# A change to a kernel

A Trainium2 kernel in raw Bass. Each change is traced through the code before it is run; then its result is given, and at the end why.

## The inputs

From the reference program:

~~~python
D_MODEL = 1024
BATCH = 1
SEQ = 512
DEPTH = 2
CHUNK = 64
Q_BLOCK = 128
N_MEM = 256
EPS = 1e-6
DA_HEADS = 4
DA_DIM = 64
DA_VDIM = 2 * DA_DIM
SB_HEADS = 4
SB_DIM = 64
MLA_HEADS = 4
MLA_NOPE = 64
MLA_ROPE = 32
MLA_V = 64
MLA_Q_RANK = 256
MLA_KV_RANK = 128
ROPE_THETA = 10000.0
NUM_BUCKETS = 32
MAX_DISTANCE = 128
MEM_HEADS = 4
MEM_DIM = 64
D_FF = 4 * D_MODEL
MIX_WIDTH = DA_HEADS * DA_VDIM + SB_HEADS * SB_DIM + MLA_HEADS * MLA_V
IN_SIZES = (DA_HEADS * 2 * DA_DIM, DA_HEADS * 2 * DA_DIM, DA_HEADS * DA_VDIM,
            SB_HEADS * SB_DIM, SB_HEADS * SB_DIM, SB_HEADS * SB_DIM,
            MLA_Q_RANK, MLA_KV_RANK, MLA_ROPE)
IN_COLS = sum(IN_SIZES)
HEAD_DIM = 64
N_MIXERS = 2
A_Q_HEADS = 16
A_KV_HEADS = 4
A_HALF_WINDOW = 128
B_GROUPS = ((128, 1), (512, 4), (2048, 16))
B_Q_HEADS = 8
B_KV_HEADS = 2
D_FF_2 = -(-8 * D_MODEL // (3 * 256)) * 256
A_QKV = (A_Q_HEADS + 2 * A_KV_HEADS) * HEAD_DIM
A_OUT = A_Q_HEADS * HEAD_DIM
N_B_LAYERS = DEPTH // 2
def setup_inputs(seed=0):
    out = dict(first_inputs(seed))
    for name, value in second_inputs(seed + 1).items():
        if name != "x":
            out[name + "_2"] = value
    return out
def setup_inputs(seed=0):
    import zlib
    import numpy as np
    out = dict(_drawn_inputs(seed))
    spreads = {}
    factors = {'mix_norm_g': 3.663,
     'da_q_norm_g': 8.0,
     'da_k_norm_g': 8.0,
     'da_subln_g': 8.0,
     'sb_out_g': 7.999,
     'mla_cq_norm_g': 8.0,
     'mla_ckv_norm_g': 6.316,
     'mla_q_norm_g': 8.0,
     'mla_k_norm_g': 8.0,
     'mla_out_g': 8.0,
     'memx_norm_g': 8.0,
     'mem_norm_g': 8.0,
     'mem_q_norm_g': 8.0,
     'mem_k_norm_g': 8.0,
     'ffn_norm_g': 3.57,
     'norm_mix_2': 6.577,
     'norm_ffn_2': 3.848,
     'a_sink_2': 8.0}
    for name, (base, spread) in spreads.items():
        noise = np.random.default_rng([zlib.crc32(name.encode()), seed]).standard_normal(out[name].shape)
        drawn = base * np.exp(spread * noise) if base else spread * noise
        out[name] = jnp.asarray(drawn.astype(out[name].dtype))
    for name, factor in factors.items():
        out[name] = (out[name] * factor).astype(out[name].dtype)
    return out
~~~

## The kernel

This version passes the check below. Parts that the changes do not touch are left out, as marked.

~~~python
import math
from contextlib import ExitStack
import numpy as np
import concourse.bass as bass
from concourse import mybir
F32 = mybir.dt.float32
F32R = mybir.dt.float32r
ACT = mybir.ActivationFunctionType
ALU = mybir.AluOpType
AX = mybir.AxisListType
P = 128
D = 1024
# ... lines 13 to 15 left out
LAYERS = 2
# ... lines 17 to 21 left out
HD = 64
# ... lines 23 to 44 left out
G_IN, G_UQ, G_OUT, G_MQ, G_MO, G_FF = 3, 25, 32, 40, 42, 50
# ... lines 46 to 49 left out
F_LAYER = F_MIX + 8 * FF_CHUNKS
# ... lines 51 to 62 left out
BANKS = 4
# ... lines 64 to 81 left out
(K_DAQ, K_DAK, K_SBO, K_MLAO, K_MEMQ, K_MEMK, K_SUBLN, K_CKV, K_CQ0, K_CQ1, K_MLAQ, K_MLAK,
 K_ROPEQ, K_ROPEK) = range(14)
KINDS = 12
# ... lines 85 to 175 left out
        self.g_tile = sem("g_tile")
        self.g_evac = sem("g_evac")
# ... lines 178 to 220 left out
class Mix:
    def __init__(self, sem):
# ... lines 223 to 228 left out
        self.sq = sem("mx_sq")
# ... lines 230 to 234 left out
        self.rope = sem("mx_rope")
# ... lines 236 to 291 left out
class Raw:
    def __init__(self, sem):
        self.hi = sem("raw_hi")
        self.lo = sem("raw_lo")
        self.sq = sem("raw_sq")
        self.sum = sem("raw_sum")
        self.rs = sem("raw_rs")
class HeadNorm:
    def __init__(self, sem, kind, turn):
        self.turn = turn
        self.sq = sem(kind + "_sq")
# ... lines 303 to 324 left out
def build(nc, t, out):
    with ExitStack() as ctx:
# ... lines 327 to 332 left out
        HF = nc.alloc_sbuf_tensor_at("HF", [P, 2 * KT, S], F32, offset=h_at)
# ... lines 334 to 337 left out
        PROJ = sb("PROJ", [P, 18, S])
# ... lines 339 to 351 left out
        PTS = sb("PTS", [P, 2, S])
# ... lines 353 to 363 left out
        PC = sb("PC", [P, KINDS + 2, LAYERS, 1])
# ... lines 365 to 373 left out
        PS = ctx.enter_context(nc.psum_tensor("PS", [P, 8, S], F32))
# ... lines 375 to 380 left out
        mix = Mix(sem)
# ... lines 382 to 391 left out
        inv_h, inv_l = INV[:, 0, :], INV[:, 1, :]
        sums_lhs = lambda x, whole: C[:, (C_WHOLE if whole else C_HALF) - 2 * x:(C_WHOLE if whole else C_HALF) - 2 * x + 32]
        q_nope, q_rope, k_rope = PROJ[:, 4:6, :], PROJ[:, 6, :], PROJ[:, 7, :]
        k_nope = ARENA[:, 0:1024].rearrange("p (t n) -> p t n", t=2)
        roots = lambda n: ARENA[:, 1024 + P * (n % 2):1024 + P * (n % 2) + P]
        eps_l = ARENA[:, 1536:1792].rearrange("p (t i c) -> p t i c", t=2, i=QT)
        cq_lo = ATTR[:, 1536:2560].rearrange("p (t n) -> p t n", t=2)
        sq_kv = RS[:, 1, :]
        sq_cq = SQ
        sq_ya = PTS[:, 0, :], PTS[:, 1, :], RS[:, 0, :], HF[:, 7, :]
        sq_ml = [PTS[:, 0, :], PTS[:, 1, :]] + [HF[:, 13, :], HF[:, 14, :], HF[:, 15, :], HF[:, 5, :]]
        kv_root = SM[:, 0:QT]
        def mem_half(L, lo, k):
            if L:
                return MEMTR[:, k, :] if lo else ATTR[:, N_MEM * k:N_MEM * k + N_MEM]
            return U[:, lo, k // 4, k // 2 % 2, 256 * (k % 2):256 * (k % 2) + 256]
        sq_memk = RS[:, 1, :].rearrange("p (j n) -> p j n", j=2)
        memk_root = RS[0:HD, 0, P:2 * P]
        mem_q = ARENA[:, 0:1024].rearrange("p (t n) -> p t n", t=2)
        sq_memq = RS
        end_sum = RS[:, 1, :]
        end_rs = SM[:, 0:QT]
        SU_X = 2 + MT + 1
        mem_root = ARENA[:, 1024:1024 + P]
        mem_rs = MB[:, 0:16].rearrange("p (i h) -> p i h", i=QT)
        mem_nm = lambda u: MB[:, 16 + 2 * (u % 2):18 + 2 * (u % 2)]
        mem_l = lambda u: MB[:, 20 + 2 * (u % 2):22 + 2 * (u % 2)]
        mem_rl = lambda u: MB[:, 24 + 2 * (u % 2):26 + 2 * (u % 2)]
        mem_p = lambda u, hh: ATT[:, 512 * (u % 2) + N_MEM * hh:512 * (u % 2) + N_MEM * hh + N_MEM]
        dav = VV[:, 0:2048].rearrange("p (i c) -> p i c", i=QT)
# ... lines 422 to 428 stand in the diff
        ml_lsum = lambda u, hh: SM[:, 8 + 2 * u + hh:9 + 2 * u + hh]
        ml_p = lambda u, hh: ATT[:, 1024 * (u % 2) + S * hh:1024 * (u % 2) + S * hh + S]
        ml_pt = lambda u, hh: (SQ if u % 2 else PTS)[:, hh, :]
        av = VV[:, 0:1024].rearrange("p (i c) -> p i c", i=QT)
        bv0 = VV[:, 0:512].rearrange("p (i c) -> p i c", i=QT)
        bv12 = VV[:, 512:1536].rearrange("p (i c) -> p i c", i=DIL)
        h32 = PS[:, BANKS:BANKS + 3, :]
        pa1 = PA[:, 0:64].rearrange("p (k l t o) -> p k l t o", k=4, l=LAYERS, o=1)
        G_MIX, G_MEMX, G_MEM, G_FFN = range(4)
        pa2 = PA[:, 64:96].rearrange("p (k l t) -> p k l t", k=2, l=2)
        pafin = PA[:, 96:104]
        ada_panel = lambda g: PROJ[:, 4 * g:4 * g + 4, :].rearrange("p a n -> p (a n)")
        ada_row = RS[:, 0, :]
        ada_rows = PTS[:, 0, 0:P]
        def ada_pair(h, k):
            return PROJ[:, 8 * (h % 2):8 * (h % 2) + 8, :].rearrange("p a n -> p (a n)").rearrange("p (g x) -> p g x", g=2)[:, :, 256 * k:256 * k + 256]
        def da_steps(u):
            return range(5 * u, 5 * u + 5) if u < 12 else range(60, 66) if u == 12 else range(10 * u - 64, 10 * u - 54)
        def da_dense(u):
            return [x // 8 if x < 64 else 4 + x // 16 for x in da_steps(u) if (x % 8 == 7 if x < 64 else x % 16 == 15)]
        squares = SQ[:, 0, :], SQ[:, 1, :], PTS[:, 0, :], PTS[:, 1, :]
        squares_all = squares + tuple(HF[:, i, :] for i in range(4))
        memf = MEMT[:, :, :].rearrange("p a n -> p (a n)")
        def by_residue(x):
            return x.rearrange("p (j a) -> p a j", a=DIL)
        mods = MOD[:, :].rearrange("p (l c) -> p l c", l=2)
        dbf = DB[:, :, :].rearrange("p a n -> p (a n)")
        nsl_a = C[:, C_SLA:C_SLA + A_Q].rearrange("p (h o) -> p h o", o=1)
        projf = PROJ[:, :, :].rearrange("p a n -> p (a n)")
# ... lines 458 to 654 left out
        def _(pool):
# ... lines 656 to 658 left out
            def split(at):
# ... lines 660 to 663 left out
                pool.tensor_scalar(WH[b][:, :], RAW[b][:, :], 1.0, 1.0, ALU.mult, ALU.mult).then_inc(s.split_hi, 1)
                pool.wait_ge(s.split_hi, at + 1)
                pool.tensor_tensor(WL[b][:, :], RAW[b][:, :], WH[b][:, :].bitcast(F32), ALU.subtract).then_inc(s.split_done, 1)
            def split_part(at, q, x):
                b, c = at % 2, slice(512 * q, 512 * q + 512)
                if q == 0:
                    pool.wait_ge(raw_ready[b], 16 * loads(at))
                    pool.wait_ge(s.panels_begun, at + 2)
                    apart(pool)
                pool.tensor_scalar(WH[b][:, c], RAW[b][:, c], 1.0, 1.0, ALU.mult, ALU.mult).then_inc(s.part_hi, 1)
                pool.wait_ge(s.part_hi, x + 1)
                pool.tensor_tensor(WL[b][:, c], RAW[b][:, c], WH[b][:, c].bitcast(F32), ALU.subtract).then_inc(s.part_lo, 1)
                if q == 3:
                    pool.sem_inc(s.split_hi, 1)
                    pool.wait_ge(s.part_lo, x + 1)
                    pool.sem_inc(s.split_done, 1)
            def memory_split(i):
                y, gain = MEMT[:, i, :], pa1[:, G_MEM, 1, i, :]
                pool.tensor_scalar(mem_half(1, 0, i), y, gain, 1.0, ALU.mult, ALU.mult).then_inc(s.m_hi, 1)
                pool.wait_ge(s.m_hi, KT + 2 * i + 1)
                pool.tensor_scalar(y, y, gain, 1.0, ALU.mult, ALU.mult).then_inc(s.m_hi, 1)
                pool.wait_ge(s.m_hi, KT + 2 * i + 2)
                pool.tensor_tensor(mem_half(1, 1, i), y, mem_half(1, 0, i).bitcast(F32), ALU.subtract).then_inc(s.m_lo, 1)
            for L in range(LAYERS):
                pb = L * PN_LAYER
                for n in range(PN_IN + 8):
                    split(pb + n)
                for n in range(PN_IN + 8, PN_OUT):
                    for q in range(4):
                        split_part(pb + n, q, 16 * L + 4 * (n - PN_IN - 8) + q)
# ... lines 694 to 699 stand in the diff
                for n in range(PN_OUT + 1, PN_LAYER):
                    split(pb + n)
                    i = (n - PN_FF) // 2 - 1
                    if L == 0 and (n - PN_FF) % 2 and 0 <= i < KT:
                        memory_split(i)
            for at in range(PN_A, PN_A + 2):
                split(at)
            pool.wait_ge(s.dist_in, 16)
            for h in range(A_Q):
                pool.tensor_scalar(win_bias(h), near, nsl_a[:, h, :], None, ALU.mult).then_inc(wa.bias, 1)
                if h in (1, 7):
                    split(PN_A + 2 + h // 7)
            pool.wait_ge(s.nsink, 1)
            for p in range(WIN_PAIRS + 1):
                if p < WIN_PAIRS:
                    if p >= 3:
                        pool.wait_ge(wa.pt, 2 * (p - 2))
                    pool.tensor_copy(win_sinks(p), NSINK[:, 2 * (p // QT):2 * (p // QT) + 2, :]).then_inc(wa.sink, 1)
                if p in win_parts:
                    x = win_parts.index(p)
                    split_part(PN_A + 4 + x // 4, x % 4, 16 * LAYERS + x)
            for at in range(PN_A + 9, PN_ALL):
                split(at)
        @block.tensor
        def _(pe):
            mm = pe.matmul
            def begin(at):
                pe.wait_ge(s.split_done, at + 3)
            def panel_t(b, at, tiles, g, bank0=0, n=S, tile_sem=None, evac=None, act=None, between=None):
# ... lines 729 to 805 left out
            def head_sums(a, count, q, last, width=lambda x: S, rows=P, whole=lambda x: False):
                for g in range(4):
                    pe.wait_ge(a.sq, count + 4 * q + g + 1)
# ... lines 809 to 909 left out
            for L in range(LAYERS):
# ... lines 911 to 1022 left out
                    ins.then_inc(da.pt, 1)
                def pv(u):
                    h, i = divmod(u, QT)
                    pe.wait_ge(da.pc, L * 16 + (u + 1))
                    if i == 0 and h:
                        pe.wait_ge(da.y, L * DA_HEADS + h)
                    for c in range(i + 1):
                        ins = mm(PS[:, 5, P * i:P * i + P], dav[:, c, h * P:h * P + P], PTS[:, u % 2, c * P:c * P + P],
                                 start=c == 0, stop=c == i)
                    if i == QT - 1:
                        ins.then_inc(da.o, 1)
                dense, n_units = dense_steps(), DA_HEADS * QT
                for u in range(n_units + 2):
                    steps = da_steps(u) if u < n_units else ()
                    if u < n_units:
                        scores(u)
                    for x in steps[:len(steps) // 2]:
                        next(dense)
                    if u >= 2:
                        pt(u - 2)
                    for x in steps[len(steps) // 2:]:
                        next(dense)
                    if u >= 2:
                        pv(u - 2)
                pe.drain().then_inc(s.left_pe, 1)
                enter(pe, st + 2)
                fb, tn, gu = L * F_LAYER, L * 5, gb + G_UQ
                emptied = lambda n: fb + BANKS + n + 1
                def feed(n):
                    pe.wait_ge(s.f_evac, fb + n + (4 if n == 22 else 3))
# ... lines 1053 to 1059 stand in the diff
                def token_spread(bank, n, row, wide=HD):
                    for c in range(QT):
                        for x in range(P // wide):
                            a = 32 * c + row + x
                            ins = mm(bank[wide * x:wide * x + wide, P * c:P * c + P], ident[:, a:a + 1].to_broadcast([P, wide]), roots(n),
                                     start=True, stop=True)
                    ins.then_inc(s.f_tile, 1)
                for c in range(QT):
                    ins = mm(PS[:, 5, c:c + 1], sq_kv[:, P * c:P * c + P], ones[:, 0:1], start=True, stop=True)
                ins.then_inc(mix.kv_ss, 1)
                b = (pb + PN_UQ) % 2
                begin(pb + PN_UQ)
                def up(n, ks, hi, lo, col):
                    bank = PS[:, n % BANKS, :]
                    pe.wait_ge(s.g_evac, gu + n + 1)
                    for k in range(ks):
                        c = slice(col + 384 * k, col + 384 * k + P)
                        ins = mm(bank, WL[b][:, c], hi(k), start=k == 0, stop=False)
                        if n == 0 and k == 0:
                            ins.then_inc(s.panels_begun, 1)
# ... lines 1080 to 1105 stand in the diff
                    for x, (hh, j) in enumerate(order):
                        r = slice(HD * hh, HD * hh + HD)
                        if x == 5:
                            pe.wait_ge(mix.z2, it + 1)
                        ins = mm(ZP(hh, j), PROJ[r, 10 + tp, P * j:P * j + P], PROJ[r, 8 + tp, P * j:S], start=x < 5, stop=False,
                                 skip_group_check=True)
                        if x == 0:
                            ins.then_inc(mix.z2, 1)
                    for hh, j in order:
                        ins = mm(ZP(hh, j)[:, 0:P], ident_r, sbneg_r, start=False, stop=False, skip_group_check=True)
                    ins.then_inc(mix.z, 1)
                def sb_rest(tp, hh):
                    it = L * 2 + tp
                    if hh == 0 and tp == 0:
                        keep_on(5, 10)
                    elif hh == 0:
                        pe.wait_ge(s.f_evac, fb + OUT_FEED[6] + 3)
                        keep_on(6 + OUT_FEED[6] % 2, 10)
                    pe.wait_ge(mix.sp, it * 8 + hh + 1)
                    for j in (0, 1, 3):
                        mm(ZP(hh, j), ntri, SP(hh, j), start=False, stop=j == QT - 1, skip_group_check=True)
                    if hh:
                        pe.wait_ge(mix.a, it * 2 + 1)
                    else:
                        pe.wait_ge(mix.sp, it * 8 + 2)
                    mm(ZP(hh, 2), ntri, SP(hh, 2), start=False, stop=False, skip_group_check=True)
                    mm(ZP(hh, 2)[:, P:2 * P], nones, SP(hh, 3), start=False, stop=True, skip_group_check=True)
                    for j in range(2):
                        mm(ZP(hh, j)[:, P:2 * P], nones, SP(hh, j + 1)[:, 0:P], start=False, stop=False, skip_group_check=True)
                    last, *both = sb_later(hh)
# ... lines 1136 to 1141 left out
                def sb_values(tp):
                    it = L * 2 + tp
                    pe.wait_ge(mix.a, it * 2 + 2)
                    if tp:
                        pe.wait_ge(mix.y, L * 4 + 1)
                    for j in range(QT):
                        for hh in range(2):
                            v0 = P * tp + HD * hh
                            ins = mm(PS[HD * hh:HD * hh + HD, 5, P * j:S], sbv[:, j, v0:v0 + HD], SP(hh, j), start=j == 0, stop=j == QT - 1)
                    ins.then_inc(mix.o, 1)
                def out_steps():
                    for i in range(KT):
# ... lines 1154 to 1157 left out
                        bank = feed(OUT_FEED[i])
# ... lines 1159 to 1173 left out
                pe.wait_ge(s.g_evac, gu + 7 + BANKS)
                pe.wait_ge(mix.rt, tn + TN_YA + 1)
                sb_scores(0)
                pe.wait_ge(mix.rope, L * 2 + 2)
                for x, y in enumerate((q_rope, k_rope)):
                    mm(feed(5 + x), ROT[:, :], y, start=True, stop=True).then_inc(s.f_tile, 1)
                quart = lambda x: C[:, C_QUART - 4 * x:C_QUART - 4 * x + 32]
                token_sums(TN_ML, 5, [(sums_lhs(0, False), sq_ml[0]), (sums_lhs(1, False), sq_ml[1]), (quart(0), sq_ml[2]),
                                      (quart(1), sq_ml[3]), (sums_lhs(2, False), sq_ml[4]), (sums_lhs(3, False), sq_ml[5]),
# ... lines 1183 to 1185 left out
                for x in range(4):
                    token_spread(feed(10 + x), TN_ML, 2 * x)
                for x in range(2):
                    token_spread(feed(14 + x), TN_ML, 4 * x, MLA_ROPE)
# ... lines 1190 to 1199 left out
                def scores(u):
# ... lines 1201 to 1207 left out
                    for hh in range(2):
                        r = slice(HD * hh, HD * hh + HD)
                        mm(ml_s(u, hh)[:, 0:n], q_nope[r, t, P * i:P * i + P], k_nope[r, t, 0:n], start=True, stop=False)
                    for hh in range(2):
                        r = slice(MLA_ROPE * (2 * t + hh), MLA_ROPE * (2 * t + hh) + MLA_ROPE)
                        mm(ml_s(u, hh)[:, 0:n], q_rope[r, P * i:P * i + P], k_rope[r, 0:n], start=False, stop=False)
# ... lines 1214 to 1225 left out
                def pv(u):
# ... lines 1227 to 1231 left out
                    for c in range(i + 1):
                        for hh in range(2):
                            v0 = P * t + HD * hh
                            ins = mm(PS[HD * hh:HD * hh + HD, 4 + t, P * i:P * i + P], mlv[:, c, v0:v0 + HD],
# ... lines 1236 to 1250 left out
                for u in range(2 * QT):
                    if u + 2 < 2 * QT:
                        scores(u + 2)
                    if u in (2, 3):
                        pe.wait_ge(mix.r, tn + TN_YB + 1)
                        token_spread(feed(19 + u), TN_YB, 2 * (u - 2))
# ... lines 1257 to 1283 left out
                token_spread(feed(23), TN_YC, 0)
# ... lines 1285 to 1290 left out
                token_spread(feed(24), TN_YC + 1, 0)
# ... lines 1292 to 1302 left out
                for k in range(KT):
# ... lines 1304 to 1313 left out
                    pe.wait_ge(raw.sq, L * 16 + k + 1)
# ... lines 1315 to 1417 left out
                for k in range(KT):
# ... lines 1419 to 1428 left out
                    pe.wait_ge(raw.sq, L * 16 + KT + k + 1)
# ... lines 1430 to 1786 left out
        def _(act):
# ... lines 1788 to 1795 left out
            def norm_root(b, sums=7):
                act.wait_ge(s.nsum, b + KT)
                f(RS[:, 0, 0:P], PS[:, sums, 0:P], ACT.Sqrt, scale=1.0 / D, bias=eps).then_inc(s.nrs, 1)
# ... lines 1799 to 1805 left out
            def norm_roots(b, tiles, src, width):
# ... lines 1807 to 1809 left out
                f(RS[:, 0, 0:P], PS[:, 7, 0:P], ACT.Sqrt, scale=1.0 / width, bias=eps).then_inc(s.nrs, 1)
# ... lines 1811 to 1827 left out
            def head_square(a, count, x, y, rows=slice(0, P)):
                if x >= 4:
                    act.wait_ge(a.ss, count // 4 + x // 4)
                f(squares[x % 4][rows, 0:y.shape[1]], y, ACT.Square).then_inc(a.sq, 1)
            def head_roots(a, stage, tiles, width=HD):
                act.wait_ge(a.ss, (stage + 1) * tiles // 4)
                at = 3 * (stage + a.turn)
                f(PS[:, 7, :], PS[:, 7, :], ACT.Sqrt, scale=1.0 / width, bias=eps).then_inc(s.hr, 1)
# ... lines 1836 to 1874 left out
            f(SM[:, SM_MR:SM_MR + MT], SM[:, SM_MS:SM_MS + MT], ACT.Sqrt, scale=1.0 / D, bias=eps).then_inc(s.su_act, 1)
            act.wait_ge(s.su_pc, 1)
            f(SM[:, SM_C:SM_C + KT], PA[:, 104:112], ACT.Silu)
            for i in range(KT):
                act.wait_ge(s.su_tr, i + 1)
                f(mem_half(0, 0, i), PS[:, i % BANKS, 0:N_MEM], ACT.Copy, scale=pa1[:, G_MEM, 0, i, :]).then_inc(s.m_hi, 1)
# ... lines 1881 to 1893 left out
            f(NSINK[:, :, :], SINK[:, :, :], ACT.Copy, scale=-1.0).then_inc(s.nsink, 1)
# ... lines 1895 to 1897 left out
            for L in range(LAYERS):
# ... lines 1899 to 1914 left out
                f(memk_root, PS[0:HD, 3, 0:P], ACT.Sqrt, scale=1.0 / HD, bias=eps[0:HD, :]).then_inc(me.k_rt, 1)
# ... lines 1916 to 1925 left out
                def take_dense(x):
                    bank = 6 + x % 2
                    if x < 2:
                        act.wait_ge(s.g_tile, g + 12 + x + 1)
                        f(sq_cq[:, x, :], PS[:, bank, :], ACT.Square)
                        f(PROJR[:, 12 + x, :], PS[:, bank, :], ACT.Copy, scale=PC[:, K_CQ0 + x, L, :]).then_inc(mix.cq_hi, 1)
# ... lines 1932 to 1936 left out
                    elif x in (4, 5):
                        act.wait_ge(s.g_tile, g + 12 + x + 1)
                        f(PROJ[:, 4 + x, :], PS[:, bank, :], ACT.Copy, scale=HD ** -0.5).then_inc(s.g_evac, 1)
# ... lines 1940 to 1944 left out
                for u in range(n_units + 2):
                    if u < n_units:
                        n = causal(u % QT)
                        y, z = ATT[:, S * (u % SLOTS):S * (u % SLOTS) + n], PS[:, 2 + u % 2, 0:n]
                        for m in range(2):
                            act.wait_ge(da.m, L * 32 + (2 * u + m + 1))
                            f(z if m else y, z if m else y, ACT.Exp, scale=-1.0, bias=nmx(u % 2, 2)[:, m:m + 1],
                              accum_out=lsum(u % 2, 2)[:, m:m + 1]).then_inc(da.e, 1)
                    if u >= 2:
                        n = causal((u - 2) % QT)
                        act.wait_ge(da.pt, L * 16 + (u - 1))
                        f(PTS[:, u % 2, 0:n], PS[:, 4, 0:n], ACT.Copy).then_inc(da.pc, 1)
                    for x in da_dense(u) if u < n_units else ():
                        take_dense(x)
                    if u >= 5 and u % QT == 1:
                        h = u // QT - 1
                        act.wait_ge(da.o, L * DA_HEADS + (h + 1))
                        f(PROJ[:, h, :], PS[:, 5, :], ACT.Copy).then_inc(da.y, 1)
                act.drain().then_inc(s.left_act, 1)
                root_next()
                enter(act, st + 2)
                fb, tn, gu = L * F_LAYER, L * 5, gb + G_UQ
                def square(dst, src):
                    f(dst, src, ACT.Square).then_inc(mix.sq, 1)
                def token_root(n, bank, scale, bias):
                    act.wait_ge(mix.ss, tn + n + 1)
                    f(roots(n), PS[:, bank, 0:P], ACT.Sqrt, scale=scale, bias=bias).then_inc(mix.rt, 1)
                def high(k):
                    act.wait_ge(mix.yn, L * KT + k + 1)
                    f(Hh[:, k, :], PS[:, fed_bank(Y_FEED[k]), :], ACT.Copy).then_inc(mix.yh, 1)
                def taken(n, dst, square_to=None, scale=1.0):
                    bank = PS[:, n % BANKS, :]
                    act.wait_ge(s.g_tile, gu + n + 1)
                    if square_to is not None:
                        square(square_to, bank)
                    return f(dst, bank if len(dst.shape) == 2 else bank.rearrange("p (i c) -> p i c", i=dst.shape[1]), ACT.Copy, scale=scale)
                for x in range(4):
                    square(sq_ya[x], PROJ[:, x, :])
# ... lines 1983 to 2005 stand in the diff
                    act.wait_ge(mix.z, it + 1)
                    if tp:
                        act.wait_ge(mix.o, it)
                    for hh in range(2):
                        f(sb_head(ATT, hh), sb_head(psf, hh), ACT.Abs).then_inc(mix.x, 1)
                    if tp == 0:
                        token_root(TN_ML, 5, 1.0 / MLA_DIM, C[:, C_MLB:C_MLB + 1])
                    for hh in range(2):
                        act.wait_ge(mix.x, it * 6 + hh + 1)
                        f(sb_head(ATT, hh), sb_head(ATT, hh), ACT.Exp, scale=-1.0).then_inc(mix.x, 1)
                    for hh in range(2):
                        act.wait_ge(mix.x, it * 6 + 2 + hh + 1)
                        f(sb_head(ATT, hh), sb_head(ATT, hh), ACT.Ln, bias=1.0).then_inc(mix.x, 1)
                def stick_weights(tp):
                    it = L * 2 + tp
                    for hh in range(2):
                        act.wait_ge(mix.rs, it * 2 + hh + 1)
                        f(sb_head(ATT, hh), sb_head(psf, hh), ACT.Exp).then_inc(mix.a, 1)
                def stick_out(tp):
                    act.wait_ge(mix.o, L * 2 + tp + 1)
                    square(RS[:, tp, :], PS[:, 5, :])
                    f(PROJ[:, 8 + tp, :], PS[:, 5, :], ACT.Copy).then_inc(mix.y, 1)
                stick(0)
                stick_weights(0)
                stick(1)
                stick_out(0)
                stick_weights(1)
                stick_out(1)
                token_root(TN_YB, 5, 1.0 / HD, eps)
                for u in range(-1, 2 * QT):
# ... lines 2036 to 2047 left out
                    if u in (2, 3):
                        high(2 + u)
                    if u == QT + 1:
                        act.wait_ge(mix.po, L * 2 + 1)
                        square(RS[:, 0, :], PS[:, 4, :])
# ... lines 2053 to 2056 left out
                square(RS[:, 1, :], PS[:, 5, :])
                f(PROJ[:, 13, :], PS[:, 5, :], ACT.Copy).then_inc(mix.y, 1)
                high(6)
                token_root(TN_YC + 1, 5, 1.0 / HD, C[:, C_YCB:C_YCB + 1])
                high(7)
                def raw_high(n, g, dst, gain):
                    for i in range(KT):
                        act.wait_ge(s.g_evac, BANKS + g + i + 1)
                        f(dst[:, i, :], X[:, i, :], ACT.Copy, scale=pa1[:, gain, L, i, :]).then_inc(raw.hi, 1)
                        if i >= 4:
                            act.wait_ge(raw.sum, n + i - 3)
                        f(squares[i % 4], X[:, i, :], ACT.Square).then_inc(raw.sq, 1)
                raw_high(L * 16, gb + G_OUT, PROJR, G_MEMX)
                act.wait_ge(s.g_tile, gb + G_MQ + 1)
                f(mem_q[:, 0, :], PS[:, 0, :], ACT.Copy, scale=PC[:, K_MEMQ, L, :]).then_inc(me.q0, 1)
# ... lines 2072 to 2075 left out
                f(mem_root, PS[:, 2, 0:P], ACT.Sqrt, scale=1.0 / HD, bias=C[:, C_MLB:C_MLB + 1]).then_inc(me.rt, 1)
# ... lines 2077 to 2080 left out
                for u in range(2 * QT + 1):
                    if u < 2 * QT:
                        tp, i = divmod(u, QT)
                        for hh in range(2):
                            act.wait_ge(me.nm, L * 8 + u + 1)
                            f(mem_p(u, hh), PS[:, 4 + 2 * (u % 2) + hh, 0:N_MEM], ACT.Exp, scale=mem_rs[:, i, 2 * tp + hh:2 * tp + hh + 1],
# ... lines 2087 to 2096 left out
                f(RS[:, 0, 0:P], PS[:, 7, 0:P], ACT.Sqrt, scale=1.0 / D, bias=eps).then_inc(s.nrs, 1)
# ... lines 2098 to 2132 left out
            def query(T, bank):
                act.wait_ge(s.g_tile, G_A + 4 + T + 1)
                f(PROJ[:, T, :], PS[:, bank, :], ACT.Copy, scale=HD ** -0.5).then_inc(s.g_evac, 1)
            for T in range(2):
                query(T, T)
            for p in range(WIN_PAIRS + 4):
# ... lines 2139 to 2142 left out
                if p < WIN_PAIRS:
                    act.wait_ge(wa.sink, p + 1)
                    k0, k1 = window(p % QT)
                    for hh in range(2):
                        act.wait_ge(wa.m, 2 * p + hh + 1)
                        y = win_p(p, hh)[:, 0:1 + P * (k1 - k0)]
                        f(y, y, ACT.Exp, scale=-1.0, bias=dil_nmx(p, hh), accum_out=dil_lsum(p, hh)).then_inc(wa.e, 1)
# ... lines 2150 to 2178 left out
            def query(T, bank):
                act.wait_ge(s.g_tile, G_B + T + 1)
                o = DIL_TILES[T] % (B_Q // 2)
                f(PROJ[:, DIL_TILES[T], :], PS[:, bank, :], ACT.Copy, scale=C[:, C_SLB + o:C_SLB + o + 1]).then_inc(s.g_evac, 1)
            for T in range(4, 8):
                query(T, T % BANKS)
            for p in range(DIL_PAIRS + 4):
# ... lines 2186 to 2193 left out
                if p < DIL_PAIRS:
                    for hh in range(2):
                        act.wait_ge(di.m, 2 * p + hh + 1)
                        y = dil_p(p, hh)
                        f(y, y, ACT.Exp, scale=-1.0, bias=dil_nmx(p, hh), accum_out=dil_lsum(p, hh)).then_inc(di.e, 1)
# ... lines 2199 to 2213 left out
            for i in range(KT):
# ... lines 2215 to 2218 left out
                f(PROJ[:, i, :], X[:, i, :], ACT.Copy, scale=pafin[:, i:i + 1]).then_inc(s.nh, 1)
            act.wait_ge(s.nsum, 48 + KT + 1)
            f(end_rs, PS[:, 7, 0:QT], ACT.Sqrt, scale=1.0 / D, bias=eps).then_inc(s.nrs, 1)
            act.wait_ge(s.nbc, 9)
            act.wait_ge(s.nrinv, 9)
            for i in range(QT):
                f(projf[:, 4096 + D * i:4096 + D * i + S], PS[:, i, :], ACT.Copy, scale=end_rs[:, i:i + 1]).then_inc(s.nhi, 1)
        @block.vector
        def _(dve):
# ... lines 2228 to 2231 left out
            def norm(b, n, tiles, src, gain, dst=0, shift=None, order=lambda x: x):
                v.wait_ge(s.nbc, n + 1)
                for i in range(tiles + 1):
                    if i < tiles:
                        if i >= 3:
                            v.wait_ge(s.nlo, b + (i - 2))
                        v.scalar_tensor_tensor(h32[:, i % 3, :], src(i), gain(i), PS[:, 7, :], ALU.mult, ALU.mult).then_inc(s.nh, 1)
# ... lines 2239 to 2246 left out
            def residual(tile, bank, tile_sem, evac, at, gate=1.0):
                v.wait_ge(tile_sem, at + 1)
                v.scalar_tensor_tensor(X[:, tile, :], PS[:, bank, :], gate, X[:, tile, :], ALU.mult, ALU.add).then_inc(evac, 1)
# ... lines 2250 to 2252 left out
            def softmax_units(a, base, n, width):
                for u in range(n + 1):
# ... lines 2255 to 2261 left out
                    if u < n:
                        v.wait_ge(a.m, at + 1)
                        v.tensor_scalar(nmx(b), mx(b), -1.0, None, ALU.mult).then_inc(a.nm, 1)
                    if u >= 1:
                        y = slot(u - 1, width(u - 1))
                        v.wait_ge(a.r, at)
                        v.tensor_scalar(y, y, rsum(o), None, ALU.mult).then_inc(a.dg, 1)
# ... lines 2269 to 2280 left out
            def pair_norms(a, stage, tiles, src, gain, bank=lambda x: x):
                roots_inverse(a, stage)
                for x in range(tiles):
                    y = src(x)
                    v.wait_ge(a.bc, stage * tiles + (x + 1))
                    v.scalar_tensor_tensor(y, y, gain(x), PS[0:y.shape[0], bank(x), 0:y.shape[1]], ALU.mult, ALU.mult).then_inc(a.qk, 1)
# ... lines 2287 to 2296 left out
            for i in range(MT):
                row = projf[:, 4096 + i * D:4096 + (i + 1) * D]
                v.tensor_scalar(row, row, SM[:, SM_MS + i:SM_MS + i + 1], None, ALU.mult).then_inc(s.su_ri, 1)
# ... lines 2300 to 2302 left out
            for i in range(KT):
                v.wait_ge(s.m_hi, i + 1)
                v.scalar_tensor_tensor(mem_half(0, 1, i), PS[:, i % BANKS, 0:N_MEM], pa1[:, G_MEM, 0, i, :], mem_half(0, 0, i).bitcast(F32),
                                       ALU.mult, ALU.subtract).then_inc(s.m_lo, 1)
# ... lines 2307 to 2314 left out
            v.tensor_tensor(prod, lp[:, :, 0, :], lp[:, :, 1, :], ALU.mult).then_inc(s.su_lam, 1)
# ... lines 2316 to 2319 left out
            v.tensor_copy(PC[:, 0:K_MLAQ, :, :], kinds[:, 0:K_MLAQ, :, :]).then_inc(s.su_mod, 1)
            for half in range(2):
                v.tensor_copy(PC[HD * half:HD * half + HD, K_MLAQ:KINDS, :, :], kinds[0:HD, K_MLAQ:KINDS, :, :]).then_inc(s.su_mod, 1)
            for h in range(MLA_HEADS):
                r = slice(MLA_ROPE * h, MLA_ROPE * h + MLA_ROPE)
                v.tensor_copy(PC[r, K_ROPEQ:K_ROPEK + 1, :, :], kinds[HD:MLA_DIM, K_MLAQ:KINDS, :, :]).then_inc(s.su_mod, 1)
            v.tensor_copy(MOD[:, :], PS[:, 7, 112:208]).then_inc(s.su_mod, 1)
            v.wait_ge(s.su_mod, 8)
            for k, l, by in ([(k, l, HD ** -0.5) for k in (K_DAQ, K_MEMQ) for l in range(LAYERS)]
                             + [(k, l, MLA_DIM ** -0.5) for k in (K_MLAQ, K_ROPEQ) for l in range(LAYERS)]
                             + [(K_SUBLN, l, 1.0 - LAM_INIT[l]) for l in range(LAYERS)]):
                v.tensor_scalar(PC[:, k, l, :], PC[:, k, l, :], by, None, ALU.mult)
# ... lines 2332 to 2336 left out
            for L in range(LAYERS):
# ... lines 2338 to 2344 left out
                for j in range(2):
                    y = MEMK[:, j, :]
                    v.scalar_tensor_tensor(y, y, PC[:, K_MEMK, L, :], PS[:, 7, 256 * j:256 * j + 256], ALU.mult, ALU.mult).then_inc(me.k, 1)
# ... lines 2348 to 2352 left out
                pair_norms(da, L, 8, lambda x: PROJ[:, x, :], lambda x: PC[:, K_DAK if x >= 4 else K_DAQ, L, :], lambda x: 4 + x % 4)
                n_units = DA_HEADS * QT
                for u in range(n_units + 1):
# ... lines 2356 to 2362 left out
                    if u >= 1:
# ... lines 2364 to 2367 left out
                        v.reciprocal(rsum(o, 2), lsum(o, 2)).then_inc(da.r, 1)
                        v.wait_ge(da.r, at + 1)
                        v.tensor_scalar(r1, r1, NLAM[:, L, :], None, ALU.mult).then_inc(da.r, 1)
                        v.tensor_scalar(y, y, r0, None, ALU.mult).then_inc(da.r, 1)
                        v.wait_ge(da.r, at + 3)
                        v.scalar_tensor_tensor(y, z, r1, y, ALU.mult, ALU.add).then_inc(da.dg, 1)
                    for x in da_dense(u) if u < n_units else ():
                        if x < 2:
                            v.wait_ge(mix.cq_hi, L * 2 + x + 1)
                            v.scalar_tensor_tensor(cq_lo[:, x, :], PS[:, 6 + x % 2, :], PC[:, K_CQ0 + x, L, :], PROJR[:, 12 + x, :].bitcast(F32),
                                                   ALU.mult, ALU.subtract).then_inc(s.g_evac, 1)
                v.drain().then_inc(s.left_dve, 1)
                enter(v, st + 2)
                fb, tn, gu = L * F_LAYER, L * 5, gb + G_UQ
                fed = lambda n: PS[:, fed_bank(n), :]
                def token_inverse(n):
                    v.wait_ge(mix.rt, tn + n + 1)
                    v.reciprocal(roots(n), roots(n)).then_inc(mix.r, 1)
                def normed(k):
                    kind = K_SUBLN if k < 4 else K_SBO if k < 6 else K_MLAO
                    v.wait_ge(s.f_tile, fb + Y_FEED[k] + 1)
                    v.scalar_tensor_tensor(fed(Y_FEED[k]), PROJ[:, Y_TILE[k], :], PC[:, kind, L, :], fed(Y_FEED[k]),
                                           ALU.mult, ALU.mult).then_inc(mix.yn, 1)
                def low(k):
                    v.wait_ge(mix.yh, L * KT + k + 1)
                    v.tensor_tensor(Hl[:, k, :], fed(Y_FEED[k]), Hh[:, k, :].bitcast(F32), ALU.subtract).then_inc(s.f_evac, 1)
                def out(i):
                    residual(i, 6 + OUT_FEED[i] % 2, s.f_tile, s.f_evac, fb + OUT_FEED[i])
                v.wait_ge(mix.kv_rt, L + 1)
                v.reciprocal(kv_root, kv_root).then_inc(mix.kv_r, 1)
# ... lines 2398 to 2409 stand in the diff
                    v.wait_ge(s.f_tile, fb + n + 1)
                    v.tensor_tensor(fed(n), fed(n), sin, ALU.mult).then_inc(mix.sin, 1)
                    v.wait_ge(mix.sin, L * 2 + x + 1)
                    v.wait_ge(mix.cos, L * 2 + x + 1)
                    v.tensor_tensor(y, y, fed(n), ALU.add).then_inc(s.f_evac, 1)
                token_inverse(TN_ML)
                for i in range(3):
                    out(i)
                for x in range(4):
                    n = 10 + x
                    y = k_nope[:, x - 2, :] if x >= 2 else q_nope[:, x, :]
                    v.wait_ge(s.f_tile, fb + n + 1)
                    v.scalar_tensor_tensor(y, y, PC[:, K_MLAK if x >= 2 else K_MLAQ, L, :], fed(n), ALU.mult, ALU.mult).then_inc(s.f_evac, 1)
                for x, y in enumerate((q_rope, k_rope)):
                    n = 14 + x
                    v.wait_ge(s.f_tile, fb + n + 1)
                    v.tensor_tensor(y, y, fed(n), ALU.mult).then_inc(s.f_evac, 1)
                psf = PS[:, :, :].rearrange("p a n -> p (a n)")
                def softplus(tp):
                    it = L * 2 + tp
                    for hh in range(2):
                        v.wait_ge(mix.x, it * 6 + 4 + hh + 1)
                        y = sb_head(ATT, hh)
                        v.scalar_tensor_tensor(y, sb_head(psf, hh), 0.0, y, ALU.max, ALU.add).then_inc(mix.sp, 1)
                    for hh in range(2):
                        last, *both = sb_later(hh)
                        if hh == 0:
                            v.wait_ge(mix.sp, it * 8 + 2)
                        v.tensor_tensor(last, SP(hh, 2)[:, P:2 * P], SP(hh, 3), ALU.add).then_inc(mix.sp, 1)
                        v.tensor_tensor(both[0], SP(hh, 1)[:, P:2 * P], SP(hh, 2)[:, 0:P], ALU.add).then_inc(mix.sp, 1)
# ... lines 2440 to 2446 left out
                def sums_squared(t):
                    l = SM[:, 8 + 8 * t:16 + 8 * t].rearrange("p (i c) -> p i c", i=QT)
                    v.wait_ge(mix.e, L * 16 + 8 * t + 8)
                    v.scalar_tensor_tensor(eps_l[:, t, :, 0:2], l, HD * EPS, l, ALU.mult, ALU.mult).then_inc(mix.pl, 1)
# ... lines 2451 to 2459 left out
                for u in range(2 * QT):
                    if u + 2 < 2 * QT:
                        greatest_logits(u + 2)
                    if u in (2, 3):
                        normed(2 + u)
# ... lines 2465 to 2467 left out
                    if u in (2, 3):
                        low(2 + u)
# ... lines 2470 to 2473 left out
                normed(6)
                low(6)
                token_inverse(TN_YC + 1)
                normed(7)
                low(7)
                def raw_low(i, n, dst, hi, gain):
                    v.wait_ge(raw.hi, n + i + 1)
                    v.scalar_tensor_tensor(dst, X[:, i, :], pa1[:, gain, L, i, :], hi.bitcast(F32), ALU.mult, ALU.subtract).then_inc(raw.lo, 1)
# ... lines 2482 to 2487 left out
                v.tensor_scalar(mem_q[:, 1, :], PS[:, 1, :], PC[:, K_MEMQ, L, :], None, ALU.mult).then_inc(me.q1, 1)
# ... lines 2489 to 2494 left out
                def greatest(u):
# ... lines 2496 to 2500 left out
                    v.tensor_tensor(mem_nm(u), mem_nm(u), mem_rs[:, i, 2 * t:2 * t + 2], ALU.mult).then_inc(me.nm, 1)
                greatest(0)
                greatest(1)
                for u in range(2 * QT):
# ... lines 2505 to 2507 left out
                    for hh in range(2):
                        y = mem_p(u, hh)
                        v.tensor_scalar(y, y, mem_rl(u)[:, hh:hh + 1], None, ALU.mult).then_inc(me.dg, 1)
# ... lines 2511 to 2523 left out
                def lo(c, e):
                    for j in range(2):
                        v.wait_ge(s.g_tile, gb + c * 2 + (G_FF + j + 1))
                        v.scalar_tensor_tensor(SQ[:, j, :], PS[:, 2 * e + j, :], 0.0, RS[:, 1, :], ALU.max, ALU.mult).then_inc(s.g_evac, 1)
# ... lines 2528 to 2530 left out
                def ada(h):
# ... lines 2532 to 2535 left out
                    for k in range(KT):
                        by = SM[:, SM_C + k:SM_C + k + 1]
                        if k:
                            v.wait_ge(s.ada_sum, KT * (L * ADA_HALVES + h) + k)
                            to = acc if k < KT - 1 else ada_row.rearrange("p (g x) -> p g x", g=2)
                            v.scalar_tensor_tensor(to, ada_pair(h, k), by, acc, ALU.mult, ALU.add).then_inc(s.ada_sum, 1)
                        else:
                            v.tensor_scalar(acc, ada_pair(h, k), by, None, ALU.mult).then_inc(s.ada_sum, 1)
                lo(0, 0)
                for c in range(FF_CHUNKS):
# ... lines 2546 to 2557 left out
                    if c - 2 == ADA_HALVES:
# ... lines 2559 to 2565 left out
                        v.scalar_tensor_tensor(GN2[:, L, :, :], total.rearrange("p (k x) -> p k x", k=2)[:, :, 8:16], 1.0, pa2[:, :, L, :],
                                               ALU.add, ALU.mult).then_inc(s.ada_add, 1)
# ... lines 2568 to 2570 left out
            def swiglu(g0, f0, u0, gate, also=None):
                def hidden(c, e):
                    for j in range(2):
                        v.wait_ge(s.r32, c * 2 + (u0 - 64 + j + 1))
                        v.wait_ge(s.g_tile, c * 4 + (g0 + 2 + j + 1))
                        v.tensor_tensor(PS[:, 2 + j, :], SQ[:, j, :], PS[:, 2 + j, :], ALU.mult).then_inc(s.u_in, 1)
# ... lines 2577 to 2593 left out
            for p in range(WIN_PAIRS + 4):
                T = (p - 7) // QT
                if p >= 7 and p % QT == 3:
                    v.wait_ge(wa.o, T + 1)
                    v.wait_ge(wa.pc[0], win_copied(QT * T + QT - 1))
                    v.tensor_tensor(PS[:, 5, :], PS[:, 5, :], dil_spread, ALU.mult).then_inc(wa.n, 1)
# ... lines 2600 to 2636 left out
            def dil_residual(i, bank, at):
                v.wait_ge(s.g_tile, at + 1)
                x = X[:, i, :].rearrange("p (j a) -> p j a", a=DIL)
                v.scalar_tensor_tensor(x, PS[:, bank, :].rearrange("p (a j) -> p j a", a=DIL), MOD[:, 64 + i:65 + i], x,
                                       ALU.mult, ALU.add).then_inc(s.g_evac, 1)
            for p in range(DIL_PAIRS + 4):
                o = (p - 7) // DIL
                if p >= 7 and p % DIL == 3:
                    v.wait_ge(di.o, o + 1)
                    v.wait_ge(di.act_pc, dil_copied(DIL * o + 3, 3)[0])
                    v.tensor_tensor(PS[:, 5, :], PS[:, 5, :], dil_spread, ALU.mult).then_inc(di.n, 1)
# ... lines 2648 to 2686 left out
            for i in range(QT):
                v.wait_ge(s.f_tile, F_END + i + 1)
                v.tensor_scalar(projf[:, 4096 + D * i + S:4096 + D * i + D], PS[:, 4 + i, :], end_rs[:, i:i + 1], None, ALU.mult).then_inc(s.f_evac, 1)
# ... lines 2690 to 2709 left out
~~~

## The check

Each version is built for the chip and then run in the instruction-level simulator with its race detector on. The run must end, and the outputs must be finite and agree with the reference within bounds. A version can fail by a data race, a semaphore race, a deadlock, NaN or inf, wrong values, a read of memory that it has not written, or a refusal by the build. The simulator fills memory that was never written with NaN and refuses most reads of bytes that still belong to an earlier tile.

## Change 1, to the kernel above

~~~diff
--- before.py
+++ after.py
@@ -422,7 +422,7 @@
         sbv = VV[:, 2048:3072].rearrange("p (i c) -> p i c", i=QT)
         mlv = ARENA[:, 3072:4096].rearrange("p (i c) -> p i c", i=QT)
         TN_YA, TN_ML, TN_YB, TN_YC = range(4)
-        TN_SQ = (0, 4, 10, 12, 13, 14)
+        TN_SQ = (0, 4, 9, 11, 12, 13)
         fed_bank = lambda n: 5 if n in (21, 22) else 6 + n % 2
         ml_s = lambda u, hh: PS[:, 2 * (u % 2) + hh, :]
         ml_nmx = lambda u, hh: SM[:, 2 * (u % 2) + hh:2 * (u % 2) + hh + 1]
@@ -694,6 +694,8 @@
                 split(pb + PN_OUT)
                 pool.wait_ge(mix.kv_ss, L + 1)
                 pool.memset(eps_l, 0.0)
+                pool.tensor_tensor(sq_ml[3], PROJ[:, 15, :], PROJ[:, 15, :], ALU.mult).then_inc(mix.rope, 1)
+                pool.tensor_scalar(k_rope, PROJ[:, 15, :], PC[:, K_ROPEK, L, :], 1.0, ALU.mult, ALU.mult).then_inc(mix.rope, 1)
                 for x, y in enumerate((q_rope, k_rope)):
                     pool.wait_ge(s.f_tile, L * F_LAYER + 5 + x + 1)
                     pool.tensor_tensor(y, y, cos, ALU.mult).then_inc(mix.cos, 1)
@@ -1053,7 +1055,7 @@
                     return PS[:, fed_bank(n), :]
                 def token_sums(n, bank, parts, more=False):
                     for x, (sel, sq) in enumerate(parts):
-                        pe.wait_ge(mix.sq, L * 14 + TN_SQ[n] + min(x + 1, TN_SQ[n + 1] - TN_SQ[n]))
+                        pe.wait_ge(mix.sq, L * 13 + TN_SQ[n] + min(x + 1, TN_SQ[n + 1] - TN_SQ[n]))
                         for c in range(QT):
                             ins = mm(PS[32 * c:32 * c + 32, bank, 0:P], sel, sq[:, P * c:P * c + P], start=x == 0, stop=x == len(parts) - 1 and not more)
                     return ins
@@ -1080,26 +1082,30 @@
                         mm(bank, WH[b][:, c], lo(k), start=False, stop=False)
                         ins = mm(bank, WH[b][:, c], hi(k), start=False, stop=k == ks - 1)
                     ins.then_inc(s.g_tile, 1)
-                for x in range(3):
+                def up_query(x):
                     up(x, 2, lambda k: PROJR[:, 12 + k, :], lambda k: cq_lo[:, k, :], P * x)
+                up_query(0)
+                up_query(1)
                 token_sums(TN_YA, 4, [(sums_lhs(x, True), sq_ya[x]) for x in range(4)]).then_inc(mix.ss, 1)
                 pe.wait_ge(mix.kv_r, L + 1)
                 bank = feed(0)
                 for c in range(QT):
                     ins = mm(bank[:, P * c:P * c + P], kv_root[:, c:c + 1].to_broadcast([P, P]), ident, start=True, stop=True)
                 ins.then_inc(s.f_tile, 1)
+                up_query(2)
                 pe.wait_ge(mix.r, tn + TN_YA + 1)
                 for x in range(2):
                     token_spread(feed(1 + x), TN_YA, 2 * x, P)
                 pe.wait_ge(s.f_evac, emptied(0))
                 for tp in range(2):
                     up(3 + tp, 1, lambda k: Hh[:, 4, :], lambda k: Hl[:, 4, :], 768 + P * tp)
+                token_spread(feed(3), TN_YA, 4, P)
                 for j in range(2):
-                    token_spread(feed(3 + j), TN_YA, 4 + 2 * j, P)
-                    pe.wait_ge(s.g_evac, gu + 5 + j + 1)
+                    pe.wait_ge(s.g_evac, gu + 6 + 2 * j)
                     fill_s((5 + j) % BANKS, (2 * j, 2 * j + 1), 256, [0],
                            lambda W, k: W[b][:, 1024:1280],
                            lambda k: 4, plain_tokens, False)
+                token_spread(feed(4), TN_YA, 6, P)
                 def sb_scores(tp):
                     it = L * 2 + tp
                     order = (0, 2), (1, 0), (0, 0), (1, 1), (0, 1), (1, 2), (0, 3), (1, 3)
@@ -1983,23 +1989,19 @@
                 act.wait_ge(mix.kv_ss, L + 1)
                 f(kv_root, PS[:, 5, 0:QT], ACT.Sqrt, scale=1.0 / P, bias=eps).then_inc(mix.kv_rt, 1)
                 token_root(TN_YA, 4, 1.0 / HD, eps)
-                for tp in range(2):
-                    taken(tp, q_nope[:, tp, :], sq_ml[tp]).then_inc(s.g_evac, 1)
+                taken(0, q_nope[:, 0, :], sq_ml[0]).then_inc(s.g_evac, 1)
+                taken(1, q_nope[:, 1, :], sq_ml[1]).then_inc(s.g_evac, 1)
                 act.wait_ge(mix.kv_n, L + 1)
                 f(Hh[:, 4, :], PS[:, 6, :], ACT.Copy).then_inc(mix.kv_hi, 1)
-                high(0)
                 act.wait_ge(s.g_tile, gu + 3)
                 square(sq_ml[2], PS[:, 2, :])
                 f(q_rope, PS[:, 2, :], ACT.Copy, scale=PC[:, K_ROPEQ, L, :]).then_inc(s.g_evac, 1)
+                high(0)
                 high(1)
                 for tp in range(2):
                     taken(3 + tp, k_nope[:, tp, :], sq_ml[4 + tp]).then_inc(s.g_evac, 1)
                 high(2)
-                taken(5, mlv[:, 0:2, :]).then_inc(s.g_evac, 1)
-                square(sq_ml[3], PROJ[:, 15, :])
-                f(k_rope, PROJ[:, 15, :], ACT.Copy, scale=PC[:, K_ROPEK, L, :]).then_inc(mix.rope, 2)
                 high(3)
-                taken(6, mlv[:, 2:4, :]).then_inc(s.g_evac, 1)
                 psf = PS[:, :, :].rearrange("p a n -> p (a n)")
                 def stick(tp):
                     it = L * 2 + tp
@@ -2398,12 +2400,18 @@
                 token_inverse(TN_YA)
                 v.wait_ge(s.f_tile, fb + 1)
                 v.scalar_tensor_tensor(fed(0), PROJ[:, 14, :], PC[:, K_CKV, L, :], fed(0), ALU.mult, ALU.mult).then_inc(mix.kv_n, 1)
-                normed(0)
                 v.wait_ge(mix.kv_hi, L + 1)
                 v.tensor_tensor(Hl[:, 4, :], fed(0), Hh[:, 4, :].bitcast(F32), ALU.subtract).then_inc(s.f_evac, 1)
-                for k in range(1, 4):
-                    normed(k)
-                    low(k - 1)
+                normed(0)
+                normed(1)
+                low(0)
+                low(1)
+                normed(2)
+                for j in range(2):
+                    v.wait_ge(s.g_tile, gu + 5 + j + 1)
+                    v.tensor_copy(mlv[:, 2 * j:2 * j + 2, :], PS[:, (5 + j) % BANKS, :].rearrange("p (i c) -> p i c", i=2)).then_inc(s.g_evac, 1)
+                low(2)
+                normed(3)
                 low(3)
                 for x, y in enumerate((q_rope, k_rope)):
                     n = 5 + x
~~~

### Trace

1. The hunks in order.
 - `TN_SQ` becomes (0, 4, 9, 11, 12, 13): indices into `mix.sq`.
 - Pool gains two instructions: `sq_ml[3]` (HF tile 14) from PROJ 15, and `k_rope` (PROJ 7) from PROJ 15 and PC, each incrementing `mix.rope` by 1.
 - `token_sums` uses a stride of 13 per layer.
 - PE: `up_query(2)` moves after `feed(0)`; the spread into `feed(4)` moves after both `fill_s` calls; their wait becomes `gu + 6 + 2 * j`.
 - ACT: `high(0)` moves after `q_rope`; both `mlv` copies and the PROJ 15 work go.
 - DVE: the `Hl[:, 4, :]` write moves up, `normed`/`low` are reordered, and two `mlv` copies from banks 1 and 2 arrive, incrementing `s.g_evac`.

2. `mix.sq` counts. ACT's squares per layer are now 4 for `sq_ya`; then `sq_ml` 0, 1, 2, 4, 5 (five, ending at 9); two from `stick_out` (11); then RS tile 0 (12) and RS tile 1 (13). This matches `TN_SQ` and the stride, so L=1 starts at 13.
 In the ML sums, x=0, 1, 2 wait 5, 6, 7. Part x=4 reads `sq_ml[4]` and waits min(5, 5), so 9, which covers squares 4 and 5. Part x=3 reads Pool's tile and its `mix.sq` wait of 8 says nothing about Pool. The earlier `pe.wait_ge(mix.rope, L * 2 + 2)` needs both Pool increments of the layer, so the tile is complete. Closed.

3. Pool's new operands. `tensor_tensor` and `tensor_scalar` act on SBUF only; the [P, 1] pointer scalar with immediate 1.0 has the form of `memory_split`. No PSUM operand appears, so the Trainium skill's ban on PSUM for GpSimd is met.
 Are PROJ 15 and the targets ready? Pool waits `mix.kv_ss >= L + 1`, which PE raises after its drain and `enter(pe, st + 2)`. PE's reads of PROJ 7 as a DA key and of HF tile 14 therefore precede it. The body of `enter` and the writer of PROJ 15 are left out; the old ACT read likewise followed only ACT's own `enter`, and the kv sum on PE relies on the same barrier for `sq_kv`. What is printed shows no gap.
 Pool later does `tensor_tensor(y, y, cos)` on `k_rope`, reading its own earlier output. It waits on `f_tile` for feed 6, which PE issues after the full `mix.rope`; the write has completed.

4. `mix.rope` used to come after ACT's `q_rope` as well. Who now orders `q_rope` before PE's feed 5? `pe.wait_ge(s.g_evac, gu + 7 + BANKS)` stands before `sb_scores(0)`. It needs all seven evacuations: both `q_nope` tiles, `q_rope`, both `k_nope` tiles and both `mlv` halves. So the ROT matmuls and later `mlv` readers are covered.

5. PE order and progress. `up(n)` waits `gu + n + 1` against an initial `gu + 4`, so n=0..3 pass at once and n=4 waits for evacuation 0. `up_query(0)` still raises `panels_begun`. `up_query(2)` needs `kv_r`, which DVE gives after ACT's kv root. ACT then runs tiles 0 and 1, waits `kv_n` and writes `Hh[:, 4, :]`; DVE's `kv_n` comes from `feed(0)`, issued before `up_query(2)`. ACT's wait `gu + 3` is then met. No cycle.

6. The feeds. `feed(n)` waits `fb + n + 3`, so feed 2 needs evacuation 0, the `Hl[:, 4, :]` write, now before `normed(0)`. Feed 1 is bank 7, feed 2 bank 6. Feed 3 needs `low(0)`, feed 4 needs `low(1)`. The table `Y_FEED` is left out; the spreads' rows 0, 2, 4, 6 at feeds 1 to 4 fit tiles 0 to 3.
 DVE runs `normed(0)`, `normed(1)`, `low(0)`, `low(1)`, `normed(2)`. Feeds 1 and 2 do not need `low(0)`, so `normed(1)` is reachable. ACT gives `high(0)` and `high(1)` after `q_rope`. `normed(2)` needs feed 3, issued before `fill_s`. DVE's `f_evac` order remains 0, 1, 2, 3, 4.

7. The fills. j=0 waits `gu + 6`: two evacuations, 0 and 1, because DVE cannot evacuate 5 before this fill, so bank 1 is free. j=1 waits `gu + 8`: four evacuations. ACT's tiles 0, 1, 2, 3, 4 come in order; DVE's tile 5 may come too. So the four are {0, 1, 2, 3} or {0, 1, 2, 5}. Does either let bank 2 be overwritten while tile 2 is unread? Both contain tile 2.
 Moreover DVE reaches its copy only after `low(1)`, which waits for ACT's `high(1)`, behind `q_rope` on ACT, a strict FIFO engine. Bank 2 is free in each case.
 Are the two increments a semaphore race? ACT's tile 3 follows `high(1)`, and DVE's tile 5 follows `low(1)` and `g_tile >= gu + 6`; nothing printed orders one against the other. The fourth count can come from either engine. The larger threshold makes the protected bank the same in both cases, so memory safety closes. A detector that demands a single set of increments per wait would object; this remains a risk.

8. Can j=1 deadlock? Tile 3's evacuation needs `g_tile >= gu + 4` and `high(1)`. `high(1)` needs `yn` 2 from `normed(1)`, hence feed 2, already issued. Tile 4 follows, then `high(2)` from `normed(2)`. DVE's j=1 copy waits for the fill, then `low(2)`, then `normed(3)` with feed 4, whose `low(1)` is done. ACT's `high(3)` follows. All advance.

9. The DVE copies. `mlv[:, 2 * j:2 * j + 2, :]` is [P, 2, 256] from a 512-column bank viewed the same way: legal, one PSUM input. The waits `gu + 6` and `gu + 7` name the fills. While DVE reads banks 1 and 2, ACT reads banks 3, 0 and 7, and PE writes bank 2 or 6; none is DVE's current bank. `sb_scores(0)` waits for all seven, so reuse of banks 0 to 3 is ordered.

10. Other moved accesses. `up_query(2)` reads PROJR 12, 13 and `cq_lo`; no printed writer touches these before ACT's `stick(0)`, which waits `mix.z` from later on PE. The last YA spread reads `roots(0)`; the next user of that slot is TN_YB, after `stick_out`. Pool's rope work now stands behind `split(pb + PN_OUT)`, but the old cosine product stood there too, with only the two ROT matmuls in between on PE.

11. Weighing. No data hazard, missing write or cycle was found. The riskiest new access is the j=1 fill into bank 2 with `s.g_evac` raised by two engines; `gu + 6 + 2 * j` closes it for memory, since every set of four contains tile 2. The residual danger is a strict semaphore-race report at that same wait. The forecast is a pass, with a semaphore race as the main alternative.

Verdict before the run: it passes the check (chance of passing: 62 in 100).

### Result

The version failed with a semaphore race.

~~~text
SemaphoreRace: DVE (I-17229) increments semaphore 128:g_evac from 34 to 35 and is not ordered after PE (I-3317)'s wait for it >= 33, which can be met by Activation (I-15092) (incremented it to 33) and also by this update: on hardware the wait may pass after either.
~~~

## Trying a fix

Step 7 named this risk. With `gu` = 25, PE's wait for 33 is the `j = 1` wait, met by ACT's tile 3. DVE's 34 to 35 is its tile 5 copy. The wait needs only three counts: tiles 0, 1 and 2.

~~~diff
--- before.py
+++ after.py
@@ -1102,5 +1102,5 @@
                 token_spread(feed(3), TN_YA, 4, P)
                 for j in range(2):
-                    pe.wait_ge(s.g_evac, gu + 6 + 2 * j)
+                    pe.wait_ge(s.g_evac, gu + 6 + j)
                     fill_s((5 + j) % BANKS, (2 * j, 2 * j + 1), 256, [0],
                            lambda W, k: W[b][:, 1024:1280],
~~~

At `j = 1` the wait becomes `gu + 7`, counting ACT's tiles 0, 1 and 2. DVE's first `mlv` copy follows `low(1)`, hence `high(1)` and `q_rope`, so its increment is ordered after all three counted ones; ACT's tile 3 follows in queue order. Bank 2 is free by then. The `j = 0` wait is unchanged, and `gu + 7 + BANKS` still counts all seven. The remaining risk is a fault in left-out lines that the first one hid. Chance of passing: 88 in 100.

The patched version passed the check.

The run confirms that the semaphore race is gone at `gu + 6 + j` and that no second fault shows in the simulator; the patched version was not run on a chip. The patch cures the fault. It gives up nothing of the change: all the moves stay, and only this threshold returns to its value before the change. The printed lines show no other wait to mend. The run did not test the hunks one by one.

## Why change 1 failed

The message applies the rule that decides the case: a wait that one engine's increment can meet is a race when another engine's increment, ordered neither after the wait nor after the increments that it counted, can meet it too.

Before the change ACT alone evacuated tiles 0 to 6, so its queue order fixed which tiles each count stood for. In the failing version the banks were also kept safe by `feed(3)`, which needs `low(0)` and so ACT's `high(0)`, after tiles 0 to 2. By the message the wait may pass after either increment on hardware; by the printed lines either outcome leaves the banks safe. No chip run tested this.

The trace in hindsight. Step 7 found the wait and both engines, then closed it: "so memory safety closes. A detector that demands a single set of increments per wait would object; this remains a risk." It was assumed that a wait whose outcomes are all safe might be accepted. The list of failures names "a semaphore race" with no exception for safe memory, and step 7 had already shown that "The fourth count can come from either engine". Those two together pointed to a semaphore race at this wait, and step 11 should have ranked that fault above the pass.

Step 7 also credited "The larger threshold" with the protection of bank 2. That threshold was what let in the ambiguous fourth count. The chain that step 7 itself gave, from `q_rope` through `high(1)` and `low(1)` to DVE's copy, puts DVE's increments after the first three, so the threshold of three counts in the patched version is unambiguous. It missed, too, that `token_spread(feed(3), TN_YA, 4, P)`, one line before the loop, already needs `low(0)` and so ACT's `high(0)` after tile 2. The counts of steps 2, 5 and 6 recount correctly.

To carry over. When a change moves some increments of a counted semaphore to a second engine, check each wait on it that can come before all of them are in: if an increment of either engine, ordered neither after the wait nor after the increments that it counted, could supply the count, this checker fails it even where every outcome leaves the memory safe.
